# Spreading the adaLN modulation matvec over the token tiles of the projection chunks, and raising the priority of the weight splits

A Trainium2 kernel in Tile, reviewed for correctness before it was run.

## The reference

~~~python
import jax, jax.numpy as jnp
from jax import lax
import numpy as np
D_MODEL = 1024
BATCH = 1
SEQ = 1024
DEPTH = 1
CHUNK = 64
N_MIXERS = 2
HEAD_DIM = 64
N_HEADS = D_MODEL // HEAD_DIM
Q_BLOCK = 128
FOX_IN = 4 * D_MODEL + N_HEADS
D_FF = -(-8 * D_MODEL // (3 * 256)) * 256
DECAY_LORA = 64
AAA_LORA = 64
GATE_LORA = 128
N_FOX = (DEPTH + N_MIXERS - 1) // N_MIXERS
N_RWKV = DEPTH // N_MIXERS
DEEPNORM_ALPHA = (2 * DEPTH) ** 0.25
DEEPNORM_BETA = (8 * DEPTH) ** -0.25
LN_EPS = 1e-5
QK_EPS = 1e-6
GN_EPS = HEAD_DIM * 1e-5
FORGET_BIAS_INIT = 2.0
kernel_name = "fox_rwkv7_deepnorm_adaln_trunk"
def layer_norm(x, g, b):
    xf = x.astype(jnp.float32)
    mu = jnp.mean(xf, axis=-1, keepdims=True)
    var = jnp.mean(jnp.square(xf - mu), axis=-1, keepdims=True)
    return ((xf - mu) * lax.rsqrt(var + LN_EPS) * g + b).astype(x.dtype)
def rms_norm(x, g):
    xf = x.astype(jnp.float32)
    return (xf * lax.rsqrt(jnp.mean(jnp.square(xf), axis=-1, keepdims=True) + QK_EPS) * g).astype(x.dtype)
def fox_block_attention(q, k, v, F):
    T = q.shape[2]
    scale = HEAD_DIM ** -0.5
    outs = []
    for blk in range(T // Q_BLOCK):
        q0 = blk * Q_BLOCK
        L = q0 + Q_BLOCK
        s = jnp.einsum('bhqd,bhkd->bhqk', q[:, :, q0:L], k[:, :, :L]).astype(jnp.float32) * scale
        s = s + F[:, :, q0:L, None] - F[:, :, None, :L]
        causal = jnp.arange(L)[None, :] <= (q0 + jnp.arange(Q_BLOCK))[:, None]
        p = jax.nn.softmax(jnp.where(causal, s, -jnp.inf), axis=-1)
        outs.append(jnp.einsum('bhqk,bhkd->bhqd', p.astype(v.dtype), v[:, :, :L]))
    return jnp.concatenate(outs, axis=2)
def fox_mixer(h, w_in, b_f, q_g, k_g, w_o):
    B, T, D = h.shape
    proj = h @ w_in
    q, k, v, f_logit, o = jnp.split(proj, [D, 2 * D, 3 * D, 3 * D + N_HEADS], axis=-1)
    heads = lambda t: t.reshape(B, T, N_HEADS, HEAD_DIM).transpose(0, 2, 1, 3)
    q = rms_norm(heads(q), q_g)
    k = rms_norm(heads(k), k_g)
    v = heads(v)
    log_f = jax.nn.log_sigmoid(f_logit.astype(jnp.float32) + b_f)
    F = jnp.cumsum(log_f, axis=1).transpose(0, 2, 1)
    y = fox_block_attention(q, k, v, F)
    y = y.transpose(0, 2, 1, 3).reshape(B, T, D)
    return (y * jax.nn.sigmoid(o)) @ w_o
def rwkv7_step(S, inp):
    r, w, k, v, kk, a = inp
    sa = jnp.einsum('bhvk,bhk->bhv', S, -kk)
    S = S * w[:, :, None, :] + sa[..., None] * (kk * a)[:, :, None, :] + v[..., None] * k[:, :, None, :]
    return S, jnp.einsum('bhvk,bhk->bhv', S, r)
def rwkv7_mixer(h, mu, w_rkv, w0, w1, w2, a0, a1, a2, g1, g2, k_k, k_a, r_k, lnx_g, lnx_b, w_o):
    B, T, D = h.shape
    f32 = jnp.float32
    dx = jnp.pad(h, ((0, 0), (1, 0), (0, 0)))[:, :-1] - h
    xs = h[:, :, None, :] + dx[:, :, None, :] * mu
    rkv = jnp.einsum('btnd,nde->btne', xs[:, :, :3], w_rkv).astype(f32)
    r, k, v = rkv[:, :, 0], rkv[:, :, 1], rkv[:, :, 2]
    xw, xa, xg = xs[:, :, 3], xs[:, :, 4], xs[:, :, 5]
    w_log = -jax.nn.softplus(-(w0 + jnp.tanh(xw @ w1) @ w2).astype(f32)) - 0.5
    decay = jnp.exp(-jnp.exp(w_log))
    a = jax.nn.sigmoid((a0 + (xa @ a1) @ a2).astype(f32))
    g = (jax.nn.sigmoid(xg @ g1) @ g2).astype(f32)
    kk = k * k_k
    k = k * (1.0 + (a - 1.0) * k_a)
    heads = lambda t: t.reshape(B, T, N_HEADS, HEAD_DIM)
    r, k, v, decay, a, kk = heads(r), heads(k), heads(v), heads(decay), heads(a), heads(kk)
    kk = kk / jnp.maximum(jnp.linalg.norm(kk, axis=-1, keepdims=True), 1e-12)
    tm = lambda t: jnp.moveaxis(t, 1, 0)
    S0 = jnp.zeros((B, N_HEADS, HEAD_DIM, HEAD_DIM), f32)
    _, y = lax.scan(rwkv7_step, S0, (tm(r), tm(decay), tm(k), tm(v), tm(kk), tm(a)))
    y = jnp.moveaxis(y, 0, 1)
    mean = jnp.mean(y, axis=-1, keepdims=True)
    var = jnp.mean(jnp.square(y - mean), axis=-1, keepdims=True)
    y = ((y - mean) * lax.rsqrt(var + GN_EPS)).reshape(B, T, D) * lnx_g + lnx_b
    bonus = jnp.sum(r * k * r_k, axis=-1, keepdims=True) * v
    y = (y + bonus.reshape(B, T, D)) * g
    return y.astype(h.dtype) @ w_o
def swiglu(h, w_in, w_out):
    gate, up = jnp.split(h @ w_in, 2, axis=-1)
    return (jax.nn.silu(gate) * up) @ w_out
def setup_inputs(seed: int = 0) -> dict:
    key = jax.random.key(seed)
    ks = iter(jax.random.split(key, 40))
    f32 = jnp.float32
    nrm = lambda shape, s: jax.random.normal(next(ks), shape, f32) * s
    D = D_MODEL
    fan = D ** -0.5
    fox_col_scale = jnp.ones((FOX_IN,), f32).at[2 * D:3 * D].set(DEEPNORM_BETA)
    rkv_scale = jnp.array([1.0, 1.0, DEEPNORM_BETA], f32).reshape(1, 3, 1, 1)
    return {
        "x": nrm((BATCH, SEQ, D), 1.0),
        "c": nrm((BATCH, D), 1.0),
        "ada_w": nrm((DEPTH, D, 6 * D), 0.5 * fan),
        "ada_b": nrm((DEPTH, 6 * D), 0.02),
        "ln_g": 1.0 + nrm((DEPTH, 2, D), 0.02),
        "ln_b": nrm((DEPTH, 2, D), 0.02),
        "ffn_w_in": nrm((DEPTH, D, 2 * D_FF), fan),
        "ffn_w_out": nrm((DEPTH, D_FF, D), D_FF ** -0.5 * DEEPNORM_BETA),
        "fox_w_in": nrm((N_FOX, D, FOX_IN), fan) * fox_col_scale,
        "fox_b_f": FORGET_BIAS_INIT + nrm((N_FOX, N_HEADS), 0.1),
        "fox_q_g": 1.0 + nrm((N_FOX, HEAD_DIM), 0.02),
        "fox_k_g": 1.0 + nrm((N_FOX, HEAD_DIM), 0.02),
        "fox_w_o": nrm((N_FOX, D, D), fan * DEEPNORM_BETA),
        "rwkv_mu": jax.random.uniform(next(ks), (N_RWKV, 6, D), f32, 0.0, 1.0),
        "rwkv_w_rkv": nrm((N_RWKV, 3, D, D), fan) * rkv_scale,
        "rwkv_w0": nrm((N_RWKV, D), 0.5),
        "rwkv_w1": nrm((N_RWKV, D, DECAY_LORA), fan),
        "rwkv_w2": nrm((N_RWKV, DECAY_LORA, D), 0.1 * DECAY_LORA ** -0.5),
        "rwkv_a0": nrm((N_RWKV, D), 0.1),
        "rwkv_a1": nrm((N_RWKV, D, AAA_LORA), fan),
        "rwkv_a2": nrm((N_RWKV, AAA_LORA, D), 0.1 * AAA_LORA ** -0.5),
        "rwkv_g1": nrm((N_RWKV, D, GATE_LORA), fan),
        "rwkv_g2": nrm((N_RWKV, GATE_LORA, D), GATE_LORA ** -0.5),
        "rwkv_k_k": 0.85 + nrm((N_RWKV, D), 0.05),
        "rwkv_k_a": 1.0 + nrm((N_RWKV, D), 0.05),
        "rwkv_r_k": nrm((N_RWKV, N_HEADS, HEAD_DIM), 0.1),
        "rwkv_lnx_g": 1.0 + nrm((N_RWKV, D), 0.02),
        "rwkv_lnx_b": nrm((N_RWKV, D), 0.02),
        "rwkv_w_o": nrm((N_RWKV, D, D), fan * DEEPNORM_BETA),
    }
def reference(x, c, ada_w, ada_b, ln_g, ln_b, ffn_w_in, ffn_w_out,
              fox_w_in, fox_b_f, fox_q_g, fox_k_g, fox_w_o,
              rwkv_mu, rwkv_w_rkv, rwkv_w0, rwkv_w1, rwkv_w2, rwkv_a0, rwkv_a1, rwkv_a2,
              rwkv_g1, rwkv_g2, rwkv_k_k, rwkv_k_a, rwkv_r_k, rwkv_lnx_g, rwkv_lnx_b, rwkv_w_o):
    B, D = c.shape
    c_act = jax.nn.silu(c)
    for i in range(DEPTH):
        mods = (c_act @ ada_w[i] + ada_b[i]).reshape(B, 6, D)[:, :, None, :]
        shift1, scale1, gate1, shift2, scale2, gate2 = [mods[:, n] for n in range(6)]
        j = i // N_MIXERS
        h = x * (1.0 + scale1) + shift1
        if i % N_MIXERS == 0:
            y = fox_mixer(h, fox_w_in[j], fox_b_f[j], fox_q_g[j], fox_k_g[j], fox_w_o[j])
        else:
            y = rwkv7_mixer(h, rwkv_mu[j], rwkv_w_rkv[j], rwkv_w0[j], rwkv_w1[j], rwkv_w2[j],
                            rwkv_a0[j], rwkv_a1[j], rwkv_a2[j], rwkv_g1[j], rwkv_g2[j],
                            rwkv_k_k[j], rwkv_k_a[j], rwkv_r_k[j], rwkv_lnx_g[j], rwkv_lnx_b[j],
                            rwkv_w_o[j])
        x = layer_norm(DEEPNORM_ALPHA * x + gate1 * y, ln_g[i, 0], ln_b[i, 0])
        h = x * (1.0 + scale2) + shift2
        x = layer_norm(DEEPNORM_ALPHA * x + gate2 * swiglu(h, ffn_w_in[i], ffn_w_out[i]), ln_g[i, 1], ln_b[i, 1])
    return x
_drawn_inputs = setup_inputs
def setup_inputs(seed=0):
    import zlib
    import numpy as np
    out = dict(_drawn_inputs(seed))
    spreads = {}
    factors = {'ada_b': 6.923, 'fox_b_f': 64.0, 'fox_q_g': 54.23, 'fox_k_g': 57.667}
    for name, (base, spread) in spreads.items():
        noise = np.random.default_rng([zlib.crc32(name.encode()), seed]).standard_normal(out[name].shape)
        drawn = base * np.exp(spread * noise) if base else spread * noise
        out[name] = __import__('jax').numpy.asarray(drawn.astype(out[name].dtype))
    for name, factor in factors.items():
        out[name] = (out[name] * factor).astype(out[name].dtype)
    return out
~~~

## The kernel before

This version passed the check below.

Parts that the change does not touch are left out, as marked.

~~~python
from contextlib import ExitStack
import concourse.bass as bass
import concourse.tile as tile
from concourse import mybir
from concourse.masks import make_identity
from concourse._compat import with_exitstack
F32 = mybir.dt.float32
F32R = mybir.dt.float32r
BF16 = mybir.dt.bfloat16
AF = mybir.ActivationFunctionType
ALU = mybir.AluOpType
AX = mybir.AxisListType
PSUM = bass.MemoryType.PSUM
P = 128
T = 1024
D = 1024
H = 16
HD = 64
DFF = 2816
KT = D // P
TT = T // P
NP = H // 2
NF = DFF // P
ALPHA = 2.0 ** 0.25
LN_EPS = 1e-5
QK_EPS = 1e-6
NEG = -1.0e30
HALVES = (1, 0)
LAG = 2
GC = ((2, 1, 3, 3, 1, 3, 0, 1, 2, 1, 6, 1), (0, 1, 3, 2, 1, 3, 1, 1, 2, 3, 5, 2))
def f32(ap):
    return ap.bitcast(F32)
def move(nc, dst, src):
    (nc.sync).dma_start(dst.bitcast(F32), src.bitcast(F32))
# ... lines 35 to 52 left out
):
    nc = tc.nc
    x2 = x[0]
    adaw = ada_w[0]
    win = fox_w_in[0]
    wo = fox_w_o[0]
# ... lines 59 to 61 left out
    const = ctx.enter_context(tc.tile_pool(name="const", bufs=1))
    ident = const.tile([P, P], F32, name="ident")
    make_identity(nc, ident)
    identb = const.tile([P, P], BF16, name="identb")
    nc.vector.tensor_copy(identb, ident)
    maskb = const.tile([P, P], BF16, name="maskb")
# ... lines 68 to 72 left out
    ones = const.tile([P, P], F32, name="ones")
    nc.vector.memset(ones, 1.0)
    nhalf = const.tile([P, 16], F32, name="nhalf")
    nc.vector.memset(nhalf, -0.5)
    psS = ctx.enter_context(tc.tile_pool(name="psS", bufs=1, space=PSUM, reuse_waits="tile"))
    ps_cm = tc.tile_pool(name="ps", bufs=1, space=PSUM, reuse_waits="tile")
    ps = ps_cm.__enter__()
    def bankS(name):
        return psS.tile([P, 2, 512], F32, name=name, tag="S", bufs=2)
    def bank(tag, name):
        return ps.tile([P, 512], F32, name=name, tag=tag, bufs=3 if tag == "T" else 1)
    dram = ctx.enter_context(tc.tile_pool(name="dram", bufs=1, space=bass.MemoryType.DRAM))
    nc.scalar.preload_act_table_set("natural_log_exp_and_others")
    pro_cm = tc.tile_pool(name="pro", bufs=1, side="right", reuse_waits="tile")
    pro = pro_cm.__enter__()
    rows_c = pro.tile([KT, P], F32, name="rows_c")
    nc.sync.dma_start(rows_c, c.rearrange("o (k p) -> (o k) p", p=P))
    rows_a = pro.tile([6 * KT, P], F32, name="rows_a")
# ... lines 91 to 93 left out
    craw = pro.tile([P, KT], F32, name="craw")
    nc.vector.tensor_copy(craw, tp[:, 0:KT])
    cden = pro.tile([P, KT], F32, name="cden")
    nc.scalar.activation(cden, craw, AF.Exp, scale=-1.0)
    nc.vector.tensor_scalar(cden, cden, 1.0, None, op0=ALU.add)
    nc.vector.reciprocal(cden, cden)
    ccol = const.tile([P, KT], F32, name="ccol")
    nc.vector.tensor_tensor(ccol, craw, cden, ALU.mult)
    tp = bank("T", "tp_ab")
    nc.tensor.transpose(tp[:, 0:48], rows_a, ident[:48, :48])
    bcol = const.tile([P, 48], F32, name="bcol")
    nc.vector.tensor_copy(bcol, tp[:, 0:48])
    sh1 = pro.tile([P, KT], F32, name="sh1")
    sc1 = pro.tile([P, KT], F32, name="sc1")
    gate1b = const.tile([P, D], F32, name="gate1b")
    gate2b = const.tile([P, D], F32, name="gate2b")
    colA = const.tile([P, KT], F32, name="colA")
    colB = const.tile([P, KT], F32, name="colB")
    hTp = ctx.enter_context(tc.tile_pool(name="hT", bufs=1, reuse_waits="tile"))
    hTh, hTl = [None, None], [None, None]
    for th in (1, 0):
        hTh[th] = hTp.tile([P, KT, 512], F32R, name=f"hTh{th}", tag=f"h{th}")
        hTl[th] = hTp.tile([P, KT, 512], F32R, name=f"hTl{th}", tag=f"l{th}")
    qs = [dram.tile([2, P, T], F32R, name=f"qs{p}") for p in range(NP)]
    ks = [dram.tile([2, P, T], F32R, name=f"ks{p}") for p in range(NP)]
    vs = [dram.tile([8, T, P], F32R, name=f"vs{i}") for i in range(2)]
    fq = dram.tile([H, 4, T], F32R, name="fq")
    fk = dram.tile([H, 4, T], F32R, name="fk")
    rs_d = [[dram.tile([8, P], F32, name=f"rsd{p}_{hf}") for hf in range(2)] for p in range(NP)]
    wt_cm = tc.tile_pool(name="wt", bufs=1, reuse_waits="tile")
    wt = wt_cm.__enter__()
    def split_w(src_ap, shape, raw_tag, tag, name, pool, raw_bufs, bufs, eng=None):
        raw = pool.tile(shape, F32, name=f"{name}r", tag=raw_tag, bufs=raw_bufs)
        nc.sync.dma_start(raw, src_ap)
        hi = pool.tile(shape, F32R, name=f"{name}h", tag=tag + "h", bufs=bufs)
        lo = pool.tile(shape, F32R, name=f"{name}l", tag=tag + "l", bufs=bufs)
        nc.scalar.copy(hi, raw)
        (eng or nc.vector).tensor_tensor(lo, raw, f32(hi), ALU.subtract)
        return hi, lo
    def load_chunk(col, name, pool_from=4):
        r = []
        for k2 in range(KT // 2):
            src = win[k2 * 256:(k2 + 1) * 256, col:col + 512].rearrange("(k p) e -> p k e", p=P)
            r.append(split_w(src, [P, 2, 512], "wr", "w", f"{name}_{k2}", wt, 3, 6,
                             nc.gpsimd if k2 >= pool_from else nc.vector))
        return r
    def mm3(acc, k, kn, lh, ll, rh, rl):
        nc.tensor.matmul(acc, lh, rh, start=(k == 0), stop=False)
        nc.tensor.matmul(acc, lh, rl, start=False, stop=False)
        nc.tensor.matmul(acc, ll, rh, start=False, stop=(k == kn - 1))
    def proj_mm(acc, tt, kt, w):
        th, o = divmod(tt, 4)
        wh, wl = w[kt // 2]
        mm3(acc, kt, KT, hTh[th][:, kt, o * P:(o + 1) * P], hTl[th][:, kt, o * P:(o + 1) * P],
            wh[:, kt % 2, :], wl[:, kt % 2, :])
    accS = [bankS("acc0_0"), bankS("acc0_1")]
    accs = [accS[0][:, 0, :], accS[0][:, 1, :], accS[1][:, 0, :], accS[1][:, 1, :]]
    accs.append(bank("T", "acc0_4"))
    w0, aws, xks, aas, xts = [], {}, {}, {}, {}
    def pro_load(kt):
        aws[kt] = pro.tile([P, KT, 2, P], F32, name=f"aw{kt}", tag="aw", bufs=4)
        cut = KT // 2 if kt == 0 else KT
        for k in range(0, KT, cut):
            for n in range(2):
                nc.sync.dma_start(
                    aws[kt][:, k:k + cut, n, :],
                    adaw[k * P:(k + cut) * P, n * D + kt * P:n * D + (kt + 1) * P].rearrange("(k p) m -> p k m", p=P),
                )
        xks[kt] = pro.tile([P, TT, P], F32, name=f"xk{kt}", tag="xk", bufs=4)
        nc.sync.dma_start(xks[kt], x2[:, kt * P:(kt + 1) * P].rearrange("(t p) m -> p t m", p=P))
    def pro_w(k2):
        src = win[k2 * 256:(k2 + 1) * 256, 0:512].rearrange("(k p) e -> p k e", p=P)
        w0.append(split_w(src, [P, 2, 512], "wr", "w", f"q0_{k2}", wt, 3, 6))
    def pro_sum(kt):
        aa = aas[kt] = pro.tile([P, 2, 2, P], F32, name=f"aa{kt}", tag="aa", bufs=4)
        for k in range(KT):
            a = aa[:, k % 2]
            if k < 2:
                nc.vector.tensor_scalar(a, aws[kt][:, k], ccol[:, k:k + 1], None, op0=ALU.mult)
            else:
                nc.vector.scalar_tensor_tensor(a, aws[kt][:, k], ccol[:, k:k + 1], a, op0=ALU.mult, op1=ALU.add)
        if True:
            nc.vector.tensor_tensor(aa[:, 0], aa[:, 0], aa[:, 1], ALU.add)
    def pro_cols(kt):
        mp = bank("O", f"mp{kt}")
        for n in range(2):
            m = 1
            for i in range(m):
                nc.tensor.matmul(mp[:, n:n + 1], aas[kt][:, i, n, :], ones[:, 0:1],
                                 start=(i == 0), stop=(i == m - 1))
        nc.vector.tensor_scalar(sh1[:, kt:kt + 1], mp[:, 0:1], bcol[:, kt:kt + 1], None, op0=ALU.add)
        nc.vector.tensor_scalar(sc1[:, kt:kt + 1], mp[:, 1:2], 1.0, bcol[:, 8 + kt:9 + kt],
                                op0=ALU.add, op1=ALU.add)
# ... lines 187 to 191 left out
    def pro_h(kt):
        for th in range(2):
# ... lines 194 to 196 left out
            h32 = pro.tile([P, 512], F32, name=f"h32_{kt}_{th}", tag="h32", bufs=3)
            nc.scalar.activation(h32, xt, AF.Identity,
                                 scale=sc1[:, kt:kt + 1], bias=sh1[:, kt:kt + 1])
            eng = nc.gpsimd if kt or th else nc.vector
            eng.tensor_tensor(hTl[th][:, kt, :], h32, f32(hTh[th][:, kt, :]), ALU.subtract)
    pro_load(0)
    pro_sum(0)
# ... lines 204 to 208 left out
    for kt in range(KT):
# ... lines 210 to 219 left out
        for part in range(2):
            for tt, a in enumerate(accs):
# ... lines 222 to 226 left out
                else:
                    nc.tensor.matmul(a, hTl[th][:, kt, cs], wh[:, kt % 2, :], start=False, stop=(kt == KT - 1))
    pro_cm.__exit__(None, None, None)
    ld = [ctx.enter_context(tc.tile_pool(name="ld0", bufs=1, side="right", reuse_waits="tile"))]
    pv_cm = tc.tile_pool(name="pv", bufs=1, side="right", reuse_waits="tile")
    pv = pv_cm.__enter__()
    pw_cm = tc.tile_pool(name="pw", bufs=1, side="right", reuse_waits="tile")
    pw = pw_cm.__enter__()
    gcol = pw.tile([P, 2], F32, name="gcol")
    for i, g in enumerate((fox_q_g, fox_k_g)):
        for r in range(2):
            nc.sync.dma_start(gcol[r * HD:(r + 1) * HD, i:i + 1], g.rearrange("o d -> d o"))
    nc.vector.tensor_scalar(gcol[:, 0:1], gcol[:, 0:1], HD ** -0.5, None, op0=ALU.mult)
    bf = pw.tile([H, 1], F32, name="bf")
    nc.sync.dma_start(bf, fox_b_f.rearrange("o h -> h o"))
    xh = {}
    def qk_norm(acc, tt, nm):
        sq = pw.tile([P, 8, HD], F32, name=f"sq{nm}{tt}", tag="sq", bufs=2)
        a3 = acc.rearrange("p (h d) -> p h d", d=HD)
        nc.scalar.activation(sq, a3, AF.Square)
        ms = pw.tile([P, 8], F32, name=f"ms{nm}{tt}", tag="ms", bufs=2)
        nc.vector.tensor_reduce(ms, sq, axis=AX.X, op=ALU.add)
        nc.vector.tensor_scalar(ms, ms, 1.0 / HD, QK_EPS, op0=ALU.mult, op1=ALU.add)
        ri = pw.tile([P, 8], F32, name=f"ri{nm}{tt}", tag="ri", bufs=2)
        nc.gpsimd.tensor_tensor(ri, ms, nhalf[:, 0:8], ALU.pow)
        qn = pw.tile([P, 8, HD], F32, name=f"qn{nm}{tt}", tag="qn", bufs=7)
        nc.vector.tensor_tensor(qn, a3, ri.unsqueeze(2).to_broadcast([P, 8, HD]), ALU.mult)
        xh[nm, tt] = qn
    def qk_store(nm, ci, th):
        gi, dst = (0, qs) if nm[0] == "q" else (1, ks)
        g = gcol[:, gi:gi + 1]
        for p2 in range(2):
            st = bankS(f"st{nm}{th}{p2}")
            for i in range(4):
                qn = xh[nm, th * 4 + i].rearrange("p h d -> p (h d)")
                for k in range(2):
                    pr = p2 * 2 + k
                    nc.tensor.transpose(st[:, k, i * P:(i + 1) * P], qn[:, pr * P:(pr + 1) * P], ident)
            hi = pw.tile([P, 2, 512], F32R, name=f"qh{nm}{th}{p2}", tag="qth", bufs=1)
            lo = pw.tile([P, 2, 512], F32R, name=f"ql{nm}{th}{p2}", tag="qtl", bufs=1)
            nc.scalar.activation(hi, st, AF.Copy, scale=g)
            nc.vector.scalar_tensor_tensor(lo, st, g, f32(hi), op0=ALU.mult, op1=ALU.subtract)
            for k in range(2):
                d = dst[ci * 4 + p2 * 2 + k]
                for part, tl in ((0, hi), (1, lo)):
                    move(nc, d[part, :, th * 512:(th + 1) * 512], tl[:, k, :])
    def v_store(acc, tt, ci):
        vt = pv.tile([P, 4, 4, HD], F32R, name=f"vt{ci}{tt}", tag="vt", bufs=2)
        a4 = acc.rearrange("p (a b d) -> p a b d", b=2, d=HD)
        nc.scalar.copy(vt[:, :, 0::3, :], a4)
        nc.vector.tensor_tensor(vt[:, :, 1:3, :], a4, f32(vt[:, :, 0::3, :]), ALU.subtract)
        move(
            nc, vs[ci][:, tt * P:(tt + 1) * P, :].rearrange("h p e -> p h e"),
            vt.rearrange("p a b d -> p (a b d)").rearrange("p (h e) -> p h e", e=P),
        )
    def forget():
        wfr = pw.tile([P, KT, H], F32, name="wfr")
        nc.sync.dma_start(wfr, win[:, 3 * D:3 * D + H].rearrange("(k p) h -> p k h", p=P))
        wf = pw.tile([P, KT, 48], F32R, name="wf")
        nc.vector.memset(f32(wf), 0.0)
        nc.scalar.copy(wf[:, :, 0:H], wfr)
        nc.vector.tensor_tensor(wf[:, :, 32:48], wfr, f32(wf[:, :, 0:H]), ALU.subtract)
        onesr = pw.tile([H, 512], F32R, name="onesr")
        nc.vector.tensor_scalar(onesr, ones[:H, 0:1].to_broadcast([H, 512]), 1.0, None, op0=ALU.mult)
        prev = []
        def half(th):
# ... lines 293 to 296 left out
            def tl(nm, dt=F32):
                return pw.tile([H, 512], dt, name=f"{nm}{th}", tag=nm, bufs=1)
            t0 = tl("f0")
            nc.scalar.copy(t0, a[32:48, :])
            z = tl("f1")
            nc.vector.scalar_tensor_tensor(z, a[:H, :], bf[:, 0:1], t0, op0=ALU.add, op1=ALU.add)
            az = tl("f2")
            nc.vector.scalar_tensor_tensor(az, z, -1.0, z, op0=ALU.mult, op1=ALU.max)
            e = tl("f0")
            nc.scalar.activation(e, az, AF.Exp, scale=-1.0)
            w = tl("f2")
            nc.vector.tensor_scalar(w, e, 1.0, None, op0=ALU.add)
            lw = tl("f3")
            nc.scalar.activation(lw, w, AF.Ln)
            d = tl("f4")
            nc.vector.scalar_tensor_tensor(d, w, 1.0, e, op0=ALU.subtract, op1=ALU.subtract)
            nc.vector.reciprocal(w, w)
            nc.vector.tensor_tensor(d, d, w, ALU.mult)
            nc.vector.tensor_tensor(d, d, lw, ALU.subtract)
            lf = tl("f3")
            nc.vector.scalar_tensor_tensor(lf, z, 0.0, d, op0=ALU.min, op1=ALU.add)
            F = pw.tile([H, 512], F32, name=f"F{th}", tag=f"F{th}")
            nc.vector.tensor_tensor_scan(F, ones[:H, 0:1].to_broadcast([H, 512]), lf,
                                         prev[0][:, 511:512] if prev else 0.0, op0=ALU.mult, op1=ALU.add)
            prev.append(F)
            if th:
                warm = pw.tile([H, 1], F32, name="warm")
                nc.scalar.activation(warm, F[:, 511:512], AF.Tanh)
            Fh, Fl = tl("f0", F32R), tl("f2", F32R)
            nc.scalar.copy(Fh, F)
            nc.vector.tensor_tensor(Fl, F, f32(Fh), ALU.subtract)
            nh, nl = tl("f4", F32R), tl("f1", F32R)
            nc.vector.tensor_scalar(nh, f32(Fh), -1.0, None, op0=ALU.mult)
            nc.vector.tensor_scalar(nl, f32(Fl), -1.0, None, op0=ALU.mult)
            cs = slice(th * 512, (th + 1) * 512)
            for r in range(2):
# ... lines 333 to 337 left out
            move(nc, fk[:, 1, cs], nl)
        return half
    def out_bank(tt, name):
        return bank("O" if tt % 4 == 3 else "T", name)
    def chunk(kind, nm, ci, w, pre=(), side=None):
        for tt in range(TT):
            if tt < len(pre):
                acc = pre[tt]
            else:
                acc = out_bank(tt, f"{nm}acc{tt}")
                for kt in range(KT):
                    proj_mm(acc, tt, kt, w)
            if kind == "v":
                v_store(acc, tt, ci)
            else:
                qk_norm(acc, tt, nm)
            for f in later.pop(0, []):
                f()
            if side and tt in side:
                side[tt]()
            if kind == "qk" and tt % 4 == 3:
                later.setdefault(4 if tt < len(pre) else 3, []).append(lambda th=tt // 4: qk_store(nm, ci, th))
            for k in sorted(later):
                later.setdefault(k - 1, []).extend(later.pop(k))
    later = {}
    cols = {n: pw.tile([P, KT], F32, name=f"c{n}") for n in (3, 4)}
    def ada_piece(n, half):
        col = n * D + half * 512
        acc = pw.tile([P, 512], F32, name=f"ar{n}{half}", tag="ar", bufs=2)
        for k2 in range(KT // 2):
            raw = pw.tile([P, 2, 512], F32, name=f"aw2_{n}{half}{k2}", tag="aw2", bufs=2)
            nc.sync.dma_start(raw, adaw[k2 * 256:(k2 + 1) * 256, col:col + 512]
                              .rearrange("(k p) e -> p k e", p=P))
            for k in range(2):
                kk = k2 * 2 + k
                if kk == 0:
                    nc.vector.tensor_scalar(acc, raw[:, k], ccol[:, 0:1], None, op0=ALU.mult)
                else:
                    nc.vector.scalar_tensor_tensor(acc, raw[:, k], ccol[:, kk:kk + 1], acc,
                                                   op0=ALU.mult, op1=ALU.add)
        def finish():
            b = bank("T", f"arp{n}{half}")
            if n in (2, 5):
                dst = gate1b if n == 2 else gate2b
                abr = pw.tile([P, 512], F32, name=f"abr{n}{half}", tag="F1")
                nc.sync.dma_start(abr, ada_b[:, col:col + 512].to_broadcast([P, 512]))
                nc.tensor.matmul(b, ones, acc, start=True, stop=True)
                nc.vector.tensor_tensor(dst[:, half * 512:(half + 1) * 512], b, abr, ALU.add)
            else:
                for i in range(4):
                    nc.tensor.matmul(b[:, i:i + 1], acc[:, i * P:(i + 1) * P], ones[:, 0:1],
                                     start=True, stop=True)
                nc.vector.tensor_tensor(cols[n][:, half * 4:half * 4 + 4], b[:, 0:4],
                                        bcol[:, n * 8 + half * 4:n * 8 + half * 4 + 4], ALU.add)
        later.setdefault(3, []).append(finish)
    def ln1_cols():
        rows_l = pw.tile([2 * KT, P], F32, name="rows_l")
# ... lines 395 to 397 left out
        nc.tensor.transpose(b[:, 0:16], rows_l, ident[:16, :16])
        nc.vector.tensor_scalar(cols[4], cols[4], 1.0, None, op0=ALU.add)
        nc.vector.tensor_tensor(colA, b[:, 0:8], cols[4], ALU.mult)
        nc.vector.tensor_tensor(colB, b[:, 8:16], cols[4], ALU.mult)
        nc.vector.tensor_tensor(colB, colB, cols[3], ALU.add)
    def piece(n, half):
        return lambda: ada_piece(n, half)
    def load(h):
        pr, s = divmod(h, 2)
        pool = ld[s]
        qa = pool.tile([P, T], F32R, name=f"qa{h}", tag="qa")
        ka = pool.tile([P, T], F32R, name=f"ka{h}", tag="ka")
        qb = pool.tile([68, T], F32R, name=f"qb{h}", tag="qb")
        kb = pool.tile([68, T], F32R, name=f"kb{h}", tag="kb")
        va = pool.tile([P, TT, P], F32R, name=f"va{h}", tag="va")
# ... lines 413 to 420 left out
        move(nc, va, vs[h // 8][h % 8].rearrange("(k p) e -> p k e", p=P))
        return qa, qb, ka, kb, va
    gws = {}
    def gate_raw(pr):
        raw = ld[0].tile([P, KT, P], F32, name=f"wor{pr}", tag="owr", bufs=1)
        nc.sync.dma_start(raw, win[:, 3 * D + H + pr * P:3 * D + H + (pr + 1) * P]
                          .rearrange("(k p) e -> p k e", p=P))
        gws[pr] = [raw]
    wk0 = load_chunk(D, "k0", 4)
    chunk("qk", "q0", 0, w0, accs)
    wv0 = load_chunk(2 * D, "v0")
    chunk("qk", "k0", 0, wk0)
    wq1 = load_chunk(512, "q1")
    fh = forget()
    chunk("v", "v0", 0, wv0, side={1: piece(2, 0), 3: lambda: fh(0), 4: piece(2, 1), 6: lambda: fh(1)})
    wk1 = load_chunk(D + 512, "k1")
    chunk("qk", "q1", 1, wq1, side={1: piece(3, 0), 5: piece(3, 1)})
    wv1 = load_chunk(2 * D + 512, "v1")
    chunk("qk", "k1", 1, wk1, side={1: piece(4, 0), 5: piece(4, 1)})
    first = load(0)
    gate_raw(0)
    chunk("v", "v1", 1, wv1, side={0: piece(5, 0), 2: piece(5, 1), 5: ln1_cols})
    for k in sorted(later):
        for f in later.pop(k):
            f()
    pw_cm.__exit__(None, None, None)
    pv_cm.__exit__(None, None, None)
    wt_cm.__exit__(None, None, None)
    yp = ctx.enter_context(tc.tile_pool(name="yp", bufs=1, side="right", reuse_waits="tile"))
    y32 = yp.tile([P, NP, T], F32, name="y32")
    at_cms = []
    def right(name):
        cm = tc.tile_pool(name=name, bufs=1, side="right", reuse_waits="tile")
        at_cms.append(cm)
        return cm.__enter__()
    a_o, ld1, a_p, a_t, at = [right(f"at_{n}") for n in "olptx"]
    ld.append(ld1)
    def scores(h, tl, lcs, probs):
        qa, qb, ka, kb, _ = tl
# ... lines 460 to 464 left out
        def softmax(j, view, diag, pv, axis):
            hf, jj = divmod(j, 4)
            nc.vector.tensor_tensor(diag, diag, maskb, ALU.add)
            nm = at.tile([P, 1], F32, name=f"nm{h}_{j}", tag="nm", bufs=8)
            nc.vector.tensor_reduce(nm, view, axis=axis, op=ALU.max, negate=True)
            nc.scalar.activation(pv, view, AF.Exp, bias=nm, accum_out=lcs[hf][:, s * 4 + jj:s * 4 + jj + 1])
        for j in (4, 5, 6, 7):
            w = (j + 1) * P // 2
            st = bankS(f"s{h}_{j}")
            pt = a_p.tile([P, 2 * w], F32, name=f"p{h}_{j}", tag=f"p{j}", bufs=2)
# ... lines 475 to 480 left out
        for j in (0, 2):
            st = bankS(f"s{h}_{j}")
            pt = a_p.tile([P, (2 * j + 3) * P], F32, name=f"p{h}_{j}", tag=f"p{j}", bufs=2)
# ... lines 484 to 488 left out
            for i in range(2):
                L = (j + i + 1) * P
                softmax(j + i, st[:, i, 0:L], st[:, i, L - P:L], probs[j + i][:, 0:L], AX.X)
            yield
    def values(h, tl, probs):
# ... lines 494 to 496 left out
        def product(hf, kbk, c0, ph, pl):
# ... lines 498 to 503 left out
            if kbk == nkb - 1:
                mine = slice(s * HD, (s + 1) * HD)
                other = slice((1 - s) * HD, (2 - s) * HD)
                tmp = at.tile([P, 512], F32, name=f"yt{h}_{hf}", tag="yt", bufs=1)
                nc.scalar.copy(tmp[mine, :], o[other, :])
                nc.vector.tensor_tensor(y32[mine, h // 2, hf * 512:(hf + 1) * 512], o[mine, :], tmp[mine, :],
                                        ALU.add)
                if s:
                    gate(h // 2, hf)
        for hf in HALVES:
            for kbk in range(4 * (hf + 1)):
# ... lines 515 to 520 left out
                ph = a_t.tile([P, 512], F32R, name=f"ph{h}_{hf}_{kbk}", tag="ph", bufs=4)
                pl = a_t.tile([P, 512], F32R, name=f"pl{h}_{hf}_{kbk}", tag="pl", bufs=4)
                nc.scalar.copy(ph[:, c0:], tb[:, c0:])
                nc.vector.tensor_tensor(pl[:, c0:], tb[:, c0:], f32(ph[:, c0:]), ALU.subtract)
                while wait and len(wait) >= LAG + (wait[0][1][1] == 0):
                    f, a = wait.pop(0)
                    f(*a)
                wait.append((product, (hf, kbk, c0, ph, pl)))
                yield
    def gate_weights(pr, part):
        raw = gws[pr][0][:, part * 4:part * 4 + 4, :]
        wh = a_o.tile([P, 4, P], F32R, name=f"woh{pr}{part}", tag=f"owh{part}", bufs=1)
        wl = a_o.tile([P, 4, P], F32R, name=f"wol{pr}{part}", tag=f"owl{part}", bufs=1)
        nc.scalar.copy(wh, raw)
        nc.vector.tensor_tensor(wl, raw, f32(wh), ALU.subtract)
        gws[pr].append((wh, wl))
    def gates():
        gate_weights(0, 0)
        for pr in range(NP):
            gate_weights(pr, 1)
            for hf in HALVES:
                a = bank("T", f"og{pr}_{hf}")
                for kt in range(KT):
# ... lines 544 to 547 left out
                    for n, (l, r) in enumerate(((wh, hTh), (wl, hTh), (wh, hTl))):
                        nc.tensor.matmul(a, l[:, kt % 4, :], r[hf][:, kt, :], start=(kt == 0 and n == 0),
                                         stop=(kt == KT - 1 and n == 2))
                        if kt == KT - 1 and n == 2:
                            sg = at.tile([P, 512], F32, name=f"sg{pr}_{hf}", tag="sg", bufs=2)
# ... lines 553 to 556 left out
    def inverse_sums(pr, hf, lc):
        rc = at.tile([P, 8], F32, name=f"rc{pr}_{hf}", tag="rc", bufs=2)
# ... lines 559 to 561 left out
        rr = at.tile([8, P], F32, name=f"rr{pr}_{hf}", tag="rr", bufs=2)
        nc.vector.tensor_copy(rr, tb[:8, 0:P])
        nc.sync.dma_start(rs_d[pr][hf], rr)
        lb = at.tile([P, 512], F32, name=f"lb{pr}_{hf}", tag="lb", bufs=2)
# ... lines 566 to 575 left out
    HA, HB = HALVES
    def open_h2(hf, pool, tags):
        h2h[hf] = pool.tile([P, KT, 512], F32R, name=f"h2h{hf}", tag=tags[0])
        h2l[hf] = pool.tile([P, KT, 512], F32R, name=f"h2l{hf}", tag=tags[1])
    def wo_weights(hf, cc, raws):
        cs = slice(cc * 256, (cc + 1) * 256)
        w = []
        for k4 in range(2):
            nm = f"wo{hf}{cc}{k4}"
            pool, tag, n = raws[k4]
            raw = pool.tile([P, 4, 256], F32, name=f"{nm}r", tag=tag, bufs=n)
            nc.sync.dma_start(raw, wo[k4 * 512:(k4 + 1) * 512, cs].rearrange("(k p) e -> p k e", p=P))
            if cc % 2 == 0:
                wh, wl = [ld[0].tile([P, 4, 256], F32R, name=nm + n, tag=("qa", "ka", "qb", "kb")[k4 * 2 + i])
                          for i, n in enumerate("hl")]
            else:
                wh, wl = [wow.tile([P, 4, 256], F32R, name=nm + n, tag="w" + n, bufs=2) for n in "hl"]
# ... lines 593 to 595 left out
        return w
    def split_y(hf, pr, yh, yl, eng):
        y = y32[:, pr, hf * 512:(hf + 1) * 512]
        nc.scalar.copy(yh[:, pr, :], y)
# ... lines 600 to 604 left out
    def start(h):
        pr = h // 2
        if h % 2 == 0:
            state[pr] = {hf: at.tile([P, 8], F32, name=f"lc{pr}_{hf}", tag="lc", bufs=4) for hf in HALVES}, {}
# ... lines 609 to 639 left out
    for hf, tag in ((HA, "h"), (HB, "l")):
        accs2[hf] = hTp.tile([P, 4, D], F32, name=f"acc{hf}", tag=f"{tag}{HB}")
    h2p = ctx.enter_context(tc.tile_pool(name="h2p", bufs=1, reuse_waits="tile"))
# ... lines 643 to 645 left out
    def ln_stats(pool, st, name):
        mv = pool.tile([P, 2], F32, name=f"mv{name}", tag="mv", bufs=2)
        nc.vector.bn_aggr(mv, st)
        ve = pool.tile([P, 1], F32, name=f"ve{name}", tag="ve", bufs=2)
        nc.vector.tensor_scalar(ve, mv[:, 1:2], LN_EPS, None, op0=ALU.add)
        rstd = pool.tile([P, 1], F32, name=f"rstd{name}", tag="rstd", bufs=2)
# ... lines 652 to 657 left out
    x1d = [dram.tile([P, D], F32, name=f"x1d{tt}") for tt in range(TT)]
    had = [dram.tile([P, 512], F32, name=f"had{kt}") for kt in range(KT)]
    us = [dram.tile([2, P, T], F32R, name=f"us{ff}") for ff in range(NF)]
    def spill(tt):
        nc.sync.dma_start(x1d[tt], row(tt))
    def ffn_in(hf, pool, tags, k2s):
        for k2 in k2s:
# ... lines 665 to 670 left out
            for k in range(2):
# ... lines 672 to 675 left out
                h32 = pool.tile([P, 512], F32, name=f"h32b{hf}{kt}", tag=tags[k], bufs=1)
# ... lines 677 to 680 left out
    wor_cm, wow_cm, wop_cm = [tc.tile_pool(name=n, bufs=1, side="right", reuse_waits="tile")
                              for n in ("wor", "wow", "wop")]
    wor, wow, wop = wor_cm.__enter__(), wow_cm.__enter__(), wop_cm.__enter__()
    yh0 = wop.tile([P, KT, 512], F32R, name="yh")
    yl0 = wop.tile([P, KT, 512], F32R, name="yl")
    wop.tile([P, 24], F32, name="even")
    ORDER = (1, 6, 2, 7, 5, 4, 3)
    FIRST = 6
# ... lines 689 to 691 left out
    RAWS = ("va", "owr", "qa", "ka")
    raws, left, opened, sAB = {}, {}, [], []
    def load_w(ff, n, tag):
        t = ld[0].tile([P, KT, P], F32, name=f"wi{ff}{n}_{len(opened)}", tag=tag, **({"bufs": 1} if tag == "owr" else {}))
# ... lines 696 to 701 left out
    def open_weights():
        opened.append(yp.tile([P, 8, 2, 512], F32R, name="slots", tag="y32"))
# ... lines 704 to 707 left out
    def sums(ff):
        g, u = raws[ff]
        a11, a12, a21, a22 = [t[:, k * 4:k * 4 + 4, :] for t in (g, u) for k in range(2)]
        if not sAB:
            sAB.extend(ld[0].tile([P, 2, 512], F32, name=f"s{t}", tag=t) for t in ("qb", "kb"))
# ... lines 713 to 738 left out
    NJ = NF // 2
    seq2 = [(i, j) for i in ORDER2 for j in range(NJ)]
    sd = [[dram.tile([P, 512], F32, name=f"sd{i}_{j}") for j in range(NJ)] for i in range(8)]
    td = [dram.tile([P, 2, 2, 512], F32, name=f"td{j}") for j in range(NJ)]
    g2d = dram.tile([1, D], F32, name="g2d")
# ... lines 744 to 746 left out
    def load_raw2(m):
        i, j = seq2[m]
        tag = RAWS2[m % 6]
        t = raws2[m] = ld[0].tile([P, 2, 512], F32, name=f"r2_{m}", tag=tag, **({"bufs": 1} if tag == "owr" else {}))
# ... lines 751 to 757 left out
    for hf in HALVES:
        sts = stats[hf] = [None] * 4
        for i in range(4):
            tt = hf * 4 + i
# ... lines 762 to 766 left out
        for cc in range(4):
# ... lines 768 to 772 left out
            for i in range(4):
# ... lines 774 to 779 left out
                tmp = wop.tile([P, 256], F32, name=f"zt{tt}_{cc}", tag="zt", bufs=2)
                nc.vector.tensor_tensor(tmp, a, gate1b[:, cs], ALU.mult)
                nc.vector.scalar_tensor_tensor(row(tt)[:, cs], row(tt)[:, cs], ALPHA, tmp,
                                               op0=ALU.mult, op1=ALU.add)
                if cc == 0:
                    sts[i] = wop.tile([P, 4, 6], F32, name=f"st{tt}", tag="st", bufs=5)
# ... lines 786 to 796 left out
    for cm in (wop_cm, wow_cm, wor_cm, ps_cm):
        cm.__exit__(None, None, None)
    psA_cm = tc.tile_pool(name="psA", bufs=1, space=PSUM, reuse_waits="tile")
    psA = psA_cm.__enter__()
    Xp = ctx.enter_context(tc.tile_pool(name="Xp", bufs=1, side="right", reuse_waits="tile"))
    fp_cm = tc.tile_pool(name="fp", bufs=1, side="right", reuse_waits="tile")
    fp = fp_cm.__enter__()
    X = {}
    for n, (pool, tag) in {"T2": (hTp, f"h{HA}"), "T3": (hTp, f"l{HA}"), "T1": (Xp, "T1"), "T4": (Xp, "T4"),
                           "B22": (Xp, "B22")}.items():
        X[n] = pool.tile([P, 2, 4, 512], F32R, name=f"X{n}", tag=tag)
    for n, k0 in (("B11", 0), ("B21", 4)):
        X[n] = None
    RIGHT = {1: "B11", 2: "B21", 3: "B22", 4: "T4", 5: "T1", 6: "T2", 7: "T3"}
    fc = hTp.tile([P, 8, 512], F32, name="fc", tag=f"h{HB}")
    def moving(i, k):
        n = RIGHT[i]
        if n == "B11" or n == "B21":
            kt = k + (4 if n == "B21" else 0)
            return h2h[HA][:, kt, :], h2l[HA][:, kt, :]
        return X[n][:, 0, k, :], X[n][:, 1, k, :]
    def second_half(k):
        sp = bankS(f"h2t{k}")
# ... lines 820 to 823 left out
        a, a4 = [fp.tile([P, 512], F32, name=f"a{n}_{k}", tag=f"a{n}") for n in range(2)]
        for t, kt in ((a, k), (a4, k + 4)):
            nc.sync.dma_start(t, had[kt])
        hb = fp.tile([P, 512], F32, name=f"hb0_{k}", tag="hb0", bufs=2)
        ht = fp.tile([P, 2, 512], F32, name=f"ht_{k}", tag="hb1")
# ... lines 829 to 834 left out
        def split(*parts):
            for n, t in parts:
                nc.scalar.copy(X[n][:, 0, k, :], t)
                nc.vector.tensor_tensor(X[n][:, 1, k, :], t, f32(X[n][:, 0, k, :]), ALU.subtract)
        def others():
# ... lines 840 to 842 left out
        split(("T2", t2), ("T1", a))
        return others
    banks, fds = {}, []
    keep = tc.keep_in_program_order
    def open_bank(tag, ff, n):
        banks[tag, ff] = psA.tile([P, 512], F32, name=f"{tag}{ff}", tag=tag, bufs=n)
    def store_hidden(ff, t, i):
        nc.sync.dma_start(sd[i][ff // 2], t)
    hs = {}
    def hidden_sums(ff, k, ua, ub, va, vb):
        if k == 0:
            hs.update({n: fp.tile([P, 512], F32, name=f"hs{n}_{ff}", tag=t, **({"bufs": 2} if t == "hb0" else {}))
# ... lines 855 to 864 left out
    def out_weights(j, k):
        b11, b12 = gate1b[:, 0:512], gate1b[:, 512:1024]
        b21, b22 = gate2b[:, 0:512], gate2b[:, 512:1024]
        if k == 0:
            for n, t in enumerate((gate1b, gate2b)):
                keep(nc.sync.dma_start(t, fwo[(2 * j + n) * P:(2 * j + n + 1) * P, :]))
        elif k == 7:
            keep(nc.vector.tensor_tensor(b11, b12, b11, ALU.subtract))
            keep(nc.vector.tensor_tensor(b12, b22, b12, ALU.subtract))
        elif k == 8:
            keep(nc.vector.tensor_tensor(b22, b22, b11, ALU.subtract))
            keep(nc.vector.tensor_tensor(b21, b21, b22, ALU.subtract))
            for n, t in enumerate((gate1b, gate2b)):
                keep(nc.sync.dma_start(td[j][:, n].rearrange("p c e -> p (c e)"), t))
    RING = 14
    ring, parts = [None] * 7, {}
    def prep2(m):
        r, o = divmod(m % RING, 2)
        if ring[r] is None:
            pool, tag = ((h2p, "h"), (h2p, "l"), (hTp, f"h{HA}"), (hTp, f"l{HA}"), (Xp, "T1"), (Xp, "T4"),
                         (Xp, "B22"))[r]
            ring[r] = pool.tile([P, 2, 2, 2, 512], F32R, name=f"ring{r}", tag=tag)
        t, raw = ring[r][:, o], raws2[m]
        nc.scalar.copy(t[:, 0], raw)
        nc.vector.tensor_tensor(t[:, 1], raw, f32(t[:, 0]), ALU.subtract)
        parts[m] = t
        if m + 6 < len(seq2):
# ... lines 892 to 909 left out
    def step(n):
# ... lines 911 to 916 left out
        if first and i == 6 and not fds:
            fds.append(hTp.tile([P, 8, 512], F32, name="fd", tag=f"l{HB}"))
# ... lines 919 to 921 left out
        for k in range(4):
            hi, lo = [s[:, k * P:(k + 1) * P] for s in slot(n)]
            rh, rl = moving(i, k)
            nc.tensor.matmul(b, hi, rh, start=(first and k == 0), stop=False, skip_group_check=True)
            nc.tensor.matmul(b, hi, rl, start=False, stop=False, skip_group_check=True)
            nc.tensor.matmul(b, lo, rh, start=False, stop=(k == 3), skip_group_check=True)
        run_late(n)
        p1, sa = firsts[ff] if ff in firsts else (fc[:, ff % 4, :], fc[:, 4 + ff % 4, :])
# ... lines 930 to 932 left out
        if i == 1:
            nc.scalar.copy(p1, b)
        elif i == 2:
            nc.scalar.activation(sa, b, AF.Silu)
# ... lines 937 to 942 left out
        elif i == 4:
            nc.vector.tensor_tensor(ua, b, p1, ALU.add)
            nc.gpsimd.tensor_tensor(ua, ua, sa, ALU.mult)
            late.append((n + 2, lambda: store_hidden(ff, ua, 1 + ff % 2)))
        else:
            nc.vector.tensor_tensor(gb, b, u2, ALU.add)
            nc.scalar.activation(gb, gb, AF.Silu)
            nc.gpsimd.tensor_tensor(ub, ub, gb, ALU.mult)
            if ff % 2:
                late.append((n + 2, lambda: store_hidden(ff, ub, 4)))
# ... lines 953 to 979 left out
    fp = ctx.enter_context(tc.tile_pool(name="fo", bufs=1, side="right", reuse_waits="tile"))
    ps2 = ctx.enter_context(tc.tile_pool(name="ps2", bufs=1, space=PSUM, reuse_waits="tile"))
    rows2 = yp.tile([P, TT, D], F32, name="rows2", tag="y32")
    fpu = hTp.tile([P, 2, 4, 512], F32, name="fpu", tag=f"h{HB}")
    fu = hTp.tile([P, 2, 4, 512], F32, name="fu", tag=f"l{HB}")
    p1, u2, u3, tmp = fpu[:, 0], fpu[:, 1], fu[:, 0], fu[:, 1]
    def ln_rows(k):
        r = []
        for m, src in enumerate((ln_g, ln_b)):
            t = fp.tile([P, D], F32, name=f"ln{k}{m}", tag=f"gb{m}")
# ... lines 990 to 1039 left out
    def new_st(tt):
        return fp.tile([P, 3, 6], F32, name=f"st2_{tt}", tag="st2", bufs=2)
# ... lines 1042 to 1056 left out
    def chain_banks(i):
        if i in (6, 2):
            return [ps2.tile([P, 512], F32, name=f"y{i}_{r}", tag=f"y{r}") for r in range(4)]
# ... lines 1060 to 1102 left out
_INS = ["x", "c", "ada_w", "ada_b", "ln_g", "ln_b", "ffn_w_in", "ffn_w_out", "fox_w_in", "fox_b_f",
        "fox_q_g", "fox_k_g", "fox_w_o"]
_OUTS = [((1, 1024, 1024), "float32")]
_BACC = {"dynamic_dma_scratch_size": 1024}
def kernel(**inputs):
# ... lines 1108 to 1114 left out
    for name in _INS:
        a = _np.ascontiguousarray(inputs[name])
        arrays[f"in_{name}_dram"] = a
        args.append(nc.dram_tensor(f"in_{name}_dram", a.shape, _mybir.dt.from_np(a.dtype), kind="ExternalInput").ap())
    for i, (shape, dtype) in enumerate(_OUTS):
        dt = _mybir.dt.from_np(_np.dtype(dtype))
        args.append(nc.dram_tensor(f"out_{i}_dram", shape, dt, kind="ExternalOutput").ap())
# ... lines 1122 to 1127 left out
~~~

## The change

The four remaining modulation vectors (gate1, shift2, scale2, gate2) were each accumulated in half-row bursts of eight VectorE operations. The change cuts that work into 32 steps of one 256-row weight slab each and runs one step per token tile from the `k0` chunk onward. The next slab's load is issued one step ahead, and `keep` holds the loads and accumulations in program order. The hi/lo weight splits in `split_w` are raised in priority so that the next chunk's weights are ready for TensorE sooner.

~~~diff
--- before.py
+++ after.py
@@ -119,17 +119,19 @@
     vs = [dram.tile([8, T, P], F32R, name=f"vs{i}") for i in range(2)]
     fq = dram.tile([H, 4, T], F32R, name="fq")
     fk = dram.tile([H, 4, T], F32R, name="fk")
     rs_d = [[dram.tile([8, P], F32, name=f"rsd{p}_{hf}") for hf in range(2)] for p in range(NP)]
+    keep = tc.keep_in_program_order
     wt_cm = tc.tile_pool(name="wt", bufs=1, reuse_waits="tile")
     wt = wt_cm.__enter__()
     def split_w(src_ap, shape, raw_tag, tag, name, pool, raw_bufs, bufs, eng=None):
         raw = pool.tile(shape, F32, name=f"{name}r", tag=raw_tag, bufs=raw_bufs)
         nc.sync.dma_start(raw, src_ap)
         hi = pool.tile(shape, F32R, name=f"{name}h", tag=tag + "h", bufs=bufs)
         lo = pool.tile(shape, F32R, name=f"{name}l", tag=tag + "l", bufs=bufs)
-        nc.scalar.copy(hi, raw)
-        (eng or nc.vector).tensor_tensor(lo, raw, f32(hi), ALU.subtract)
+        with tc.high_priority():
+            nc.scalar.copy(hi, raw)
+            (eng or nc.vector).tensor_tensor(lo, raw, f32(hi), ALU.subtract)
         return hi, lo
     def load_chunk(col, name, pool_from=4):
         r = []
         for k2 in range(KT // 2):
@@ -338,9 +340,9 @@
             move(nc, fk[:, 1, cs], nl)
         return half
     def out_bank(tt, name):
         return bank("O" if tt % 4 == 3 else "T", name)
-    def chunk(kind, nm, ci, w, pre=(), side=None):
+    def chunk(kind, nm, ci, w, pre=(), side=None, ada=()):
         for tt in range(TT):
             if tt < len(pre):
                 acc = pre[tt]
             else:
@@ -354,28 +356,44 @@
             for f in later.pop(0, []):
                 f()
             if side and tt in side:
                 side[tt]()
+            if tt in ada:
+                ada_step()
             if kind == "qk" and tt % 4 == 3:
                 later.setdefault(4 if tt < len(pre) else 3, []).append(lambda th=tt // 4: qk_store(nm, ci, th))
             for k in sorted(later):
                 later.setdefault(k - 1, []).extend(later.pop(k))
     later = {}
     cols = {n: pw.tile([P, KT], F32, name=f"c{n}") for n in (3, 4)}
-    def ada_piece(n, half):
+    steps, raw_next = [], []
+    def ada_load(n, half, k2):
+        raw = pw.tile([P, 2, 512], F32, name=f"aw2_{n}{half}{k2}", tag="aw2", bufs=2)
+        keep(nc.sync.dma_start(raw, adaw[k2 * 256:(k2 + 1) * 256, n * D + half * 512:n * D + half * 512 + 512]
+                               .rearrange("(k p) e -> p k e", p=P)))
+        return raw
+    def ada_step():
+        if not steps:
+            return
+        n, half, k2 = steps.pop(0)
+        raw = raw_next.pop()
+        if k2 == 0:
+            accs2[:] = [pw.tile([P, 512], F32, name=f"ar{n}{half}", tag="ar", bufs=2)]
+        acc = accs2[0]
+        for k in range(2):
+            kk = k2 * 2 + k
+            if kk == 0:
+                keep(nc.vector.tensor_scalar(acc, raw[:, k], ccol[:, 0:1], None, op0=ALU.mult))
+            else:
+                keep(nc.vector.scalar_tensor_tensor(acc, raw[:, k], ccol[:, kk:kk + 1], acc,
+                                                    op0=ALU.mult, op1=ALU.add))
+        if steps:
+            raw_next.append(ada_load(*steps[0]))
+        if k2 == KT // 2 - 1:
+            ada_done(n, half, acc)
+    accs2 = []
+    def ada_done(n, half, acc):
         col = n * D + half * 512
-        acc = pw.tile([P, 512], F32, name=f"ar{n}{half}", tag="ar", bufs=2)
-        for k2 in range(KT // 2):
-            raw = pw.tile([P, 2, 512], F32, name=f"aw2_{n}{half}{k2}", tag="aw2", bufs=2)
-            nc.sync.dma_start(raw, adaw[k2 * 256:(k2 + 1) * 256, col:col + 512]
-                              .rearrange("(k p) e -> p k e", p=P))
-            for k in range(2):
-                kk = k2 * 2 + k
-                if kk == 0:
-                    nc.vector.tensor_scalar(acc, raw[:, k], ccol[:, 0:1], None, op0=ALU.mult)
-                else:
-                    nc.vector.scalar_tensor_tensor(acc, raw[:, k], ccol[:, kk:kk + 1], acc,
-                                                   op0=ALU.mult, op1=ALU.add)
         def finish():
             b = bank("T", f"arp{n}{half}")
             if n in (2, 5):
                 dst = gate1b if n == 2 else gate2b
@@ -399,10 +417,8 @@
         nc.vector.tensor_scalar(cols[4], cols[4], 1.0, None, op0=ALU.add)
         nc.vector.tensor_tensor(colA, b[:, 0:8], cols[4], ALU.mult)
         nc.vector.tensor_tensor(colB, b[:, 8:16], cols[4], ALU.mult)
         nc.vector.tensor_tensor(colB, colB, cols[3], ALU.add)
-    def piece(n, half):
-        return lambda: ada_piece(n, half)
     def load(h):
         pr, s = divmod(h, 2)
         pool = ld[s]
         qa = pool.tile([P, T], F32R, name=f"qa{h}", tag="qa")
@@ -425,22 +441,23 @@
         raw = ld[0].tile([P, KT, P], F32, name=f"wor{pr}", tag="owr", bufs=1)
         nc.sync.dma_start(raw, win[:, 3 * D + H + pr * P:3 * D + H + (pr + 1) * P]
                           .rearrange("(k p) e -> p k e", p=P))
         gws[pr] = [raw]
+    steps.extend((n, half, k2) for n in range(2, 6) for half in range(2) for k2 in range(KT // 2))
     wk0 = load_chunk(D, "k0", 4)
     chunk("qk", "q0", 0, w0, accs)
     wv0 = load_chunk(2 * D, "v0")
-    chunk("qk", "k0", 0, wk0)
+    chunk("qk", "k0", 0, wk0, side={1: lambda: raw_next.append(ada_load(*steps[0]))}, ada=range(2, TT))
     wq1 = load_chunk(512, "q1")
     fh = forget()
-    chunk("v", "v0", 0, wv0, side={1: piece(2, 0), 3: lambda: fh(0), 4: piece(2, 1), 6: lambda: fh(1)})
+    chunk("v", "v0", 0, wv0, side={3: lambda: fh(0), 6: lambda: fh(1)}, ada=range(TT))
     wk1 = load_chunk(D + 512, "k1")
-    chunk("qk", "q1", 1, wq1, side={1: piece(3, 0), 5: piece(3, 1)})
+    chunk("qk", "q1", 1, wq1, ada=range(TT))
     wv1 = load_chunk(2 * D + 512, "v1")
-    chunk("qk", "k1", 1, wk1, side={1: piece(4, 0), 5: piece(4, 1)})
+    chunk("qk", "k1", 1, wk1, ada=range(TT))
     first = load(0)
     gate_raw(0)
-    chunk("v", "v1", 1, wv1, side={0: piece(5, 0), 2: piece(5, 1), 5: ln1_cols})
+    chunk("v", "v1", 1, wv1, side={5: ln1_cols}, ada=range(TT))
     for k in sorted(later):
         for f in later.pop(k):
             f()
     pw_cm.__exit__(None, None, None)
@@ -842,9 +859,8 @@
             split(("T3", hb), ("T4", a4), ("B22", hb4))
         split(("T2", t2), ("T1", a))
         return others
     banks, fds = {}, []
-    keep = tc.keep_in_program_order
     def open_bank(tag, ff, n):
         banks[tag, ff] = psA.tile([P, 512], F32, name=f"{tag}{ff}", tag=tag, bufs=n)
     def store_hidden(ff, t, i):
         nc.sync.dma_start(sd[i][ff // 2], t)
~~~

## The check

The check is the build for the chip, then a run in the instruction-level simulator with its race detector on. The run must end, and the outputs must be finite and agree with the reference within bounds. The ways it can end:

A. it passes
B. a data race: two accesses to the same memory (SBUF, PSUM or DRAM) that nothing orders, a PSUM bank conflict among them
C. a semaphore race: a wait that different increments can meet, or an increment or clear that is not ordered with a wait and can change what the wait sees
D. deadlock or hang: instructions wait on each other for ever, whether the build finds the cycle, the simulator stops, or the run times out
E. NaN or inf turns up in an output or on the way
F. wrong values: finite, but they differ from the reference by more than the check allows
G. a read of memory that was never written or still holds another tile's data, or an access out of bounds
H. the build refuses the kernel: no space, an operand or instruction that the hardware rules do not allow, or a check of the builder such as low-precision accumulation
I. the chip stops the program with an error

## The review, before the run

**Step count.** `steps` holds 4 × 2 × 4 = 32 entries. The calls are 6 in `k0` (`range(2, TT)`) and 8 each in `v0`, `q1`, `k1` and `v1`, so 38 in all. Steps 0-5 fall in `k0`, 6-13 in `v0`, 14-21 in `q1`, 22-29 in `k1`, and 30-31 in `v1` at tt 0 and 1. Later calls stop at `if not steps: return`, so every step runs before `pw_cm.__exit__`.

**Raw pairing.** `raw_next` is primed at `k0` tt 1 with `steps[0]`, which tt 2 pops. Each step pops one raw and loads the following one, so slab and step index always agree. The slice `n * D + half * 512` matches the old `col`.

**`aw2`, 2 slots.** The load for step m+1 takes the slot of step m−1, whose two VectorE reads come earlier in the code. Tile orders that reuse.

**`ar`, 2 slots.** A piece ends at tile t and its `finish` runs at t+3, because `later[3]` drops by one at the end of each tile. The piece two later first writes at t+5. At most two accumulators are live, and `finish` holds its own through the `acc` argument.

**Consumers.**
- (4,1) ends at `k1` tt 1 and finishes at tt 4. `ln1_cols` reads `cols[3]` and `cols[4]` at `v1` tt 5.
- (5,1) ends at `v1` tt 1 and finishes at tt 4.

**Tag `F1`, one slot.** The writers now come in the order abr20 (`v0` tt 0), abr21 (`v0` tt 4), forget's `F1` (tt 6), abr50 (`v1` tt 0), abr51 (tt 4). Each is consumed before the next is written, and `half(1)` reads its `F1` only inside itself.

**PSUM.** `finish` still takes a `T` bank. Only its place in the tag order moves, and it never waits on a later `T` tile through data. Each result is a complete `start=True, stop=True` group. The Trainium skill's PSUM page says such a start clears flags, not data, over the bank, so the four one-column results in a bank survive one another.

**Names.** `accs2` is reused later as `accs2[hf] = hTp.tile(...)`. A list of length 1 would fail at index 1, so the kernel depends on the original container being created after `accs2 = []`. That creation is in omitted lines. `ada_step` is finished by then. Moving `keep` earlier leaves its later users intact.

**`split_w` priority.** There are 6 hi, 6 lo and 3 raw slots. With 4 weights live, the next chunk's pieces 0 and 1 split at once, while 2 and 3 wait for the current chunk's last tile. High priority reorders ready work only. The first-write order within each tag is unchanged, so no slot cycle appears from this alone.

**Least trust: `keep`.** If it orders only kept instructions, or ties one to its immediate predecessor on the engine, it agrees with the accumulator chain and the `aw2` order. If it made a kept VectorE operation wait for every earlier VectorE operation, there would be a cycle:
- Step 7 in `v0` tt 1 would wait for the `q1_2` split.
- That split waits for the last read of a `v0` weight, after tt 7.
- The `v0` tt 5 accumulator needs a `T` slot after arp21, which needs step 7.

The existing `out_weights` use, applied to single filler operations among unkept work, does not settle which meaning holds. The narrower reading looks likelier, but this is the main route to a build deadlock.

**Numerics and space.** The accumulation order over `kk`, the operands and the dtypes are identical. Tile shapes and `bufs` are unchanged, so pool sizes do not grow. No read is left without a write: `k2 == 0` with `kk == 0` initialises each accumulator with `tensor_scalar`.

Chances: A 73%, B 3%, C 1%, D 14%, E 1%, F 2%, G 2%, H 3%, I 1%.

Forecast: A

## The result

The version passed the check. It also gave the right result on a Trainium2 chip.

## Why

**Every step runs.** `steps` holds 4 × 2 × 4 = 32 entries. The calls number 6 in `k0` (`ada=range(2, TT)`) and 8 in each of `v0`, `q1`, `k1` and `v1`, so 38 in all, and `if not steps: return` absorbs the surplus. Piece (4, 1) is steps 20 to 23. It ends at `k1` tile 1 and its `finish` runs at tile 4, well before `ln1_cols` at `v1` tile 5. One call per two tiles would give 19 steps, and `ln1_cols` would read columns of `cols[4]` never written (not run).

**Each `finish` keeps its own accumulator.** `ada_done(n, half, acc)` passes the tile as an argument. `finish` runs three tiles after its piece ends, when the next piece has done two of its four slabs. Had `finish` read `accs2[0]`, every piece but the last would have used another piece's half-made sum: finite, wrong numbers (not run).

**Slots.** `ar` has two slots. A piece that ends at tile t is consumed at t+3, and the piece two later first writes at t+5. In `aw2`, the load of slab m+1 takes the slot of slab m−1, whose reads stand earlier in the code. The one `F1` slot is first written in the order `abr20`, `abr21`, forget's `F1`, `abr50`, `abr51`, each consumed before the next is written.

**Numerics.** The order over `kk`, the operands and the dtypes are as before. Only the time of issue moves, and the dependency on `acc` holds the chain together.

**The name `accs2`.** A list of length 1 could not take `accs2[hf]` at index 1. Since the build went through, the name must be bound afresh after `accs2 = []`. Without that, the build would have stopped with an index error.

**Priority in `split_w`.** The `wh` slots are filled in code order, six deep. Counting from zero, with q0, k0, v0, q1 at four each, `q1_2` is number 14 and takes the slot of number 8, `v0_0`. The split of `q1_2` stands before chunk `v0`; the last read of `v0_0` stands after it, at tile 7. So an earlier-coded split waits for later-coded matmuls. This is safe only while other ScalarE and VectorE work may pass the waiting copy and subtraction. High priority did not stop that here.

**`keep`.** Suppose a kept VectorE operation had to follow all earlier VectorE code. In code order stand the `q1_2` split, step 7 (`v0` tile 1), the `arp21` bank (tile 4), the tile 5 accumulator and the tile 7 matmuls. Step 7 would wait for the split, the split for every matmul that reads `v0_0`, tile 5's among them, tile 5's matmuls for their bank, that bank for `arp21` because banks of tag `T` are first written in code order, and `arp21` for step 7. The run ended, so `keep` does not bind that widely in this build.

If `keep` orders only kept operations among themselves, these things that a step waits for all stand earlier in the code: `ccol`, its slab's load, the previous kept operation, the `aw2` slot, and the `finish` two pieces back.

**What is not settled.** No text shown defines `keep_in_program_order`, and no run with a part left out is shown. The pass rules out the wide reading, given this slot count, but does not fix the exact rule. Whether the change saves time is not shown.

## On a chip

The check counts an unordered PSUM bank conflict as a data race, and it reported none. On a chip, the Trainium skill's PSUM page says, two engines meeting in one PSUM bank and quadrant get an error status and often wrong data rather than a stall. That rests on the skill page; for this version the chip run gave the right result, though one result does not cover every timing.

## The review in hindsight

The forecast was right. The steps that decided it were the counts: 32 steps against 38 calls, `finish` at t+3 against reuse at t+5, and the order of the five `F1` writers. With the review's notes on `aw2` and the `T` banks, they cover the buffers whose use the change moves.

The review also found a route to a deadlock under the wide reading of `keep` and worked it through: the `q1_2` split, step 7, `arp21` and the tile 5 accumulator. It closed that route only with "The narrower reading looks likelier", which no printed line proves. The 14% it left on D was therefore fair, and the run, not the reading, settled that point.

Its inference that `accs2` is created again after `accs2 = []` is borne out by the build. No real flaw shows.

## What to carry to other kernels

When a burst of work is cut into steps spread over a loop, count the steps against the calls, then place the first write, last read and deferred consumer of each tile on one tile count and compare with its slots. Check that a deferred function holds its own tile and not a shared name that the next step rebinds. When an order constraint is added beside prefetches that wait for later reads, write out the cycle the widest meaning of the constraint would make, because a prefetch earlier in the code may be waiting for work after it.
